# A change to a kernel

A Trainium2 kernel in raw Bass. Each change is traced through the code before it is run; then its result is given, and at the end why.

## The inputs

From the reference program:

~~~python
D_MODEL = 1024
BATCH = 1
SEQ = 256
DEPTH = 2
PLE_DIM = 256
FOX_HEADS = 8
FOX_HEAD_DIM = 64
FOX_WIDTH = FOX_HEADS * FOX_HEAD_DIM
Q_BLOCK = 128
POOL_WINDOWS = (2, 4, 8, 16)
POOL_GROUPS = 4
POOL_GROUP_DIM = 128
POOL_WIDTH = POOL_GROUPS * POOL_GROUP_DIM
GDN_HEADS = 4
GDN_HEAD_DIM = 128
GDN_WIDTH = GDN_HEADS * GDN_HEAD_DIM
GDN_CONV = 4
GDN_CHUNK = 64
N_BRANCHES = 3
IN_SPLITS = (3 * FOX_WIDTH, FOX_HEADS, POOL_WIDTH, 3 * GDN_WIDTH, GDN_HEADS, GDN_HEADS, GDN_WIDTH, N_BRANCHES * D_MODEL)
IN_WIDTH = sum(IN_SPLITS)
PEER_HEADS = 8
PEER_KEYS = 128
PEER_N_EXPERTS = PEER_KEYS * PEER_KEYS
PEER_QUERY_DIM = 256
PEER_HALF = PEER_QUERY_DIM // 2
PEER_TOPK = 16
PEER_TOKEN_BLOCK = 128
DEEPNORM_ALPHA = (2 * DEPTH) ** 0.25
DEEPNORM_BETA = (8 * DEPTH) ** -0.25
LN_EPS = 1e-5
RMS_EPS = 1e-6
L2_EPS = 1e-6
kernel_name = "hybrid_fox_pool_gdn_peer_deepnorm"
_drawn_inputs = setup_inputs
def setup_inputs(seed: int = 0) -> dict:
    key = jax.random.key(seed)
    ks = jax.random.split(key, 26)
    f32 = jnp.float32
    nrm = lambda k, shape, s: jax.random.normal(k, shape, f32) * s
    dt = jnp.exp(jax.random.uniform(ks[9], (DEPTH, GDN_HEADS), f32, math.log(1e-3), math.log(1e-1)))
    return {
        "x": nrm(ks[0], (BATCH, SEQ, D_MODEL), 1.0),
        "p": nrm(ks[1], (DEPTH, BATCH, SEQ, PLE_DIM), 1.0),
        "w_in": nrm(ks[2], (DEPTH, D_MODEL, IN_WIDTH), D_MODEL ** -0.5),
        "fox_fb": 3.0 + nrm(ks[3], (DEPTH, FOX_HEADS), 0.5),
        "pool_w": nrm(ks[4], (DEPTH, POOL_GROUPS, POOL_GROUP_DIM, POOL_GROUP_DIM), POOL_GROUP_DIM ** -0.5),
        "pool_scale": 1.0 + nrm(ks[5], (DEPTH, POOL_WIDTH), 0.1),
        "gdn_conv": nrm(ks[6], (DEPTH, GDN_CONV, 1, 3 * GDN_WIDTH), GDN_CONV ** -0.5),
        "gdn_a_log": jnp.log(jax.random.uniform(ks[7], (DEPTH, GDN_HEADS), f32, 1.0, 16.0)),
        "gdn_dt_bias": dt + jnp.log(-jnp.expm1(-dt)),
        "gdn_norm": 1.0 + nrm(ks[8], (DEPTH, GDN_HEAD_DIM), 0.05),
        "w_branch": nrm(ks[10], (DEPTH, N_BRANCHES, FOX_WIDTH, D_MODEL), FOX_WIDTH ** -0.5),
        "w_out": nrm(ks[11], (DEPTH, D_MODEL, D_MODEL), D_MODEL ** -0.5 * DEEPNORM_BETA),
        "ln1_g": 1.0 + nrm(ks[12], (DEPTH, D_MODEL), 0.05),
        "ln1_b": nrm(ks[13], (DEPTH, D_MODEL), 0.02),
        "peer_wq": nrm(ks[14], (DEPTH, D_MODEL, PEER_HEADS * PEER_QUERY_DIM), D_MODEL ** -0.5),
        "peer_k1": nrm(ks[15], (DEPTH, PEER_HEADS, PEER_KEYS, PEER_HALF), PEER_HALF ** -0.5),
        "peer_k2": nrm(ks[16], (DEPTH, PEER_HEADS, PEER_KEYS, PEER_HALF), PEER_HALF ** -0.5),
        "peer_u": nrm(ks[17], (DEPTH, PEER_N_EXPERTS, D_MODEL), D_MODEL ** -0.5),
        "peer_v": nrm(ks[18], (DEPTH, PEER_N_EXPERTS, D_MODEL), DEEPNORM_BETA),
        "ple_gate": nrm(ks[19], (DEPTH, D_MODEL, D_MODEL), D_MODEL ** -0.5),
        "ple_proj": nrm(ks[20], (DEPTH, PLE_DIM, D_MODEL), PLE_DIM ** -0.5 * DEEPNORM_BETA),
        "ln2_g": 1.0 + nrm(ks[21], (DEPTH, D_MODEL), 0.05),
        "ln2_b": nrm(ks[22], (DEPTH, D_MODEL), 0.02),
    }
def setup_inputs(seed=0):
    import zlib
    import numpy as np
    out = dict(_drawn_inputs(seed))
    spreads = {}
    factors = {}
    for name, (base, spread) in spreads.items():
        noise = np.random.default_rng([zlib.crc32(name.encode()), seed]).standard_normal(out[name].shape)
        drawn = base * np.exp(spread * noise) if base else spread * noise
        out[name] = __import__('jax').numpy.asarray(drawn.astype(out[name].dtype))
    for name, factor in factors.items():
        out[name] = (out[name] * factor).astype(out[name].dtype)
    return out
~~~

## The kernel

This version passes the check below. Parts that the changes do not touch are left out, as marked.

~~~python
from contextlib import ExitStack
import numpy as np
import concourse.bass as bass
from concourse import mybir
F32 = mybir.dt.float32
F32R = mybir.dt.float32r
U32 = mybir.dt.uint32
ALU = mybir.AluOpType
ACT = mybir.ActivationFunctionType
AX_X = mybir.AxisListType.X
P = 128
D = 1024
KT = D // P
T = 256
NB = T // P
DEPTH = 2
PLE = 256
FH, FD = 8, 64
GH, GD = 4, 128
CHUNK = 64
WINDOWS = (2, 4, 8, 16)
CONV = 4
BW = 512
EH, KEYS, TOPK = 8, 128, 16
NE = KEYS * KEYS
ALPHA = (2 * DEPTH) ** 0.25
LN_EPS, RMS_EPS, L2_EPS = 1e-5, 1e-6, 1e-6
MASKED = -1e30
LEVELS = 6
CAND_RUNS = ((0, 1, 16), (1, 1, 8), (2, 1, 5), (3, 1, 4), (4, 1, 3), (5, 3, 2), (8, 8, 1))
NCAND = sum(n * w for _, n, w in CAND_RUNS)
PIECE = 1024
RAWS, HIS = 7, 6
C_ID, C_TRI, C_ONES, C_BTRI, C_AFTER, C_ZERO, C_CMASK, C_DMASK = (i * P for i in range(8))
C_LEV = 8 * P
C_BAND = C_LEV + LEVELS * P
C_IOTA = C_BAND + 3 * 4 * P
C_SIGN = C_IOTA + 64
NCONST = C_SIGN + 16
Q_CONV, Q_PSC, Q_NORM = 0, 48, 52
Q_BIAS, Q_ALOG = 56, 72
Q_WS = 80
Q_PW = Q_WS + KT * 16
Q_PT = Q_PW + 512
NPARAM = Q_PT + 2 * T
RING = 8
RANKS = EH * TOPK
AHEAD = 2
SELECT_LINKS = 20
ROW_LINKS = TOPK
def steps():
    s = [("hT", b, q) for b in range(2) for q in range(2)]
    s += [("smallT",), ("pool", 0), ("pool", 1), ("small", 0), ("small", 1), ("softplus",)]
    s += [("gdn", 0, 0), ("gdn", 0, 1), ("cum", 0), ("cum", 1), ("cumT",)]
    s += [("gdn", 1, 0), ("gdn", 1, 1), ("gbc", 0), ("gbc", 1)]
    s += [("gdn", 2, 0), ("gdn", 2, 1), ("pooled", 0), ("pooled", 1), ("z", 0), ("z", 1)]
    s += [("poolmix", 0), ("poolmix", 1)]
    s += [("tr", 0, 0), ("tr", 1, 0), ("tr", 2, 0), ("fq", 0), ("fq", 1)]
    s += [("t4", k, 0) for k in range(4)]
    s += [("tr", 0, 1), ("tr", 1, 1), ("tr", 2, 1), ("fk", 0), ("fk", 1)]
    s += [("t4", k, 1) for k in range(4)]
    s += [("lt", 0), ("at", 0), ("lt", 1), ("at", 1), ("fv", 0), ("fv", 1), ("t0", 0), ("t0", 1)]
    fox = []
    for b in range(2):
        for hp in range(4):
            fox.append([("fs", b, hp, j) for j in range(2)])
            if hp:
                fox += [[("pt", b, hp - 1)], [("fo", b, hp - 1)]]
        fox += [[("pt", b, 3)], [("fo", b, 3)], [("foT", b)]]
    def gate(n):
        return [[("gate", n, c, b) for b in range(2)] for c in range(2)]
    def br(n):
        return [[("br", n, c, b) for b in range(2)] for c in range(2)]
    chain = []
    for lev in range(1, LEVELS):
        chain.append([("y", b, lev) for b in range(2)])
        chain.append([(k, b, lev) for b in range(2) for k in (("ty", "uy") if lev < LEVELS - 1 else ("uy",))])
    chain.append([("wT", 0), ("wT", 1)])
    for b in range(2):
        for c in range(2):
            chain.append([("vn", b, c)])
            chain.append([("o", b, c)] + ([("dS", b, c)] if (b, c) != (1, 1) else []))
        chain.append([("onorm", b)])
    fill = [sum(fox[i:i + 3], []) for i in range(0, len(fox), 3)] + gate(0) + gate(1) + br(0) + [[]] + br(1) + gate(2)[:1] + [[]] + gate(2)[1:]
    tail = [("oT", 0), ("oT", 1)]
    for i in range(max(len(chain), len(fill))):
        s += chain[i] if i < len(chain) else []
        s += fill[i] if i < len(fill) else []
    s += tail
    s += sum(br(2), [])
    s += [("mT", b, q) for b in range(2) for q in range(2)]
    s += [("out", 0, 0), ("out", 0, 1), ("out", 1, 0), ("ln1", 0), ("out", 1, 1), ("ln1", 1)]
    s += [("pp", 0, 0), ("h1T", 0, 0), ("h1T", 0, 1), ("pp", 1, 0), ("h1T", 1, 0), ("h1T", 1, 1), ("pp", 0, 1)]
    s += [("wqh", 0, 0), ("wq", 0, 0), ("pp", 1, 1), ("sc", 0, 0), ("sc", 1, 0), ("select", 0)]
    s += [("wqh", 0, 1), ("wq", 0, 1), ("sc", 0, 1), ("sc", 1, 1), ("texp", 0), ("select", 1)]
    s += [("wqh", 1, 0), ("wq", 1, 0), ("sc", 0, 2), ("sc", 1, 2), ("texp", 1)]
    s += [("pgw", 0, j) for j in range(4)] + [("pg", 0, 0), ("pg", 0, 1)]
    beside = {(hd - 3, 3): [("wqh", hd // 2, hd % 2)] for hd in range(3, EH)}
    beside |= {(hd - 3, 6): [("wq", hd // 2, hd % 2)] for hd in range(3, EH)}
    beside |= {(hd - 3, 9): [("sc", 0, hd), ("sc", 1, hd)] for hd in range(3, EH)}
    beside |= {(5, 3 + 3 * j): [("pgw", 1, j)] for j in range(4)}
    beside[5, 12] += [("pg", 1, 0), ("pg", 1, 1)]
    for r in range(EH):
        for i in range(TOPK):
            s += [("row", r, i)] + beside.get((r, i), [])
    s += [("ln2", 0), ("experts", 1), ("ln2", 1)]
    return s
NO_BANK = {"softplus", "onorm", "ln1", "ln2", "select", "texp", "wqh", "pgw", "row", "experts"}
STEPS = steps()
FILLS = [s for s in STEPS if s[0] not in NO_BANK]
NBANK = 6
# ... lines 112 to 137 left out
GROUPS = group_list()
GROUP_OF = {step: i for i, g in enumerate(GROUPS) for step in g[0]}
PIECES = [(i, j) for i, g in enumerate(GROUPS) for j in range(len(g[2]))]
SPLIT_PIECES = [(i, j) for i, j in PIECES if GROUPS[i][1]]
COUNTED = [(i, j) for i, j in PIECES if GROUPS[i][2][j] is None]
def dense_splits(lo):
    order = [i for i, g in enumerate(GROUPS) if g[1] and g[0][0][0] not in ("wq", "pg")]
    at = {}
    for a, b in zip(order, order[1:]):
        st = GROUPS[a][0]
        late = st[len(st) // 2] if lo else st[0]
        for j, step in enumerate((st[0], st[0], late, late)):
            at.setdefault(step, []).append((b, j))
    return at
def put_splits(at, step, places):
    for j, at_step in enumerate(places):
        at.setdefault(at_step, []).append((GROUP_OF[step], j))
def splits():
    at = dense_splits(False)
    put_splits(at, ("wq", 0, 0), (("out", 0, 1), ("out", 1, 1)))
    put_splits(at, ("wq", 0, 1), (("out", 1, 1), ("pp", 0, 0)))
    put_splits(at, ("wq", 1, 0), (("wq", 0, 1), ("wq", 0, 1)))
    put_splits(at, ("pg", 0, 0), (("wq", 1, 0), ("wq", 1, 0), ("sc", 0, 2), ("sc", 0, 2)))
    for hd in range(3, EH):
        put_splits(at, ("wq", hd // 2, hd % 2), [("row", hd - 3, i) for i in (0, 2)])
    put_splits(at, ("pg", 1, 0), [("row", 5, i) for i in (1, 4, 7, 10)])
    return at
def lo_splits():
    at = dense_splits(True)
    put_splits(at, ("wq", 0, 0), (("out", 1, 0), ("pp", 0, 1)))
    put_splits(at, ("wq", 0, 1), (("pp", 0, 1), ("pp", 0, 1)))
    put_splits(at, ("wq", 1, 0), (("wq", 0, 1), ("wq", 0, 1)))
    put_splits(at, ("pg", 0, 0), (("texp", 0), ("texp", 0), ("texp", 1), ("texp", 1)))
    for hd in range(3, EH):
        put_splits(at, ("wq", hd // 2, hd % 2), [("row", hd - 3, i) for i in (1, 3)])
    put_splits(at, ("pg", 1, 0), [("row", 5, i) for i in (2, 5, 8, 11)])
    return at
SPLIT_AT = splits()
LO_SPLIT_AT = lo_splits()
def build(nc, x, weights, params, lnrows, consts, experts, cum_rows, out):
    with ExitStack() as ctx:
        def sb(name, cols, dt=F32):
            return ctx.enter_context(nc.sbuf_tensor(name, [P, cols], dt))
        def sem(name):
            return ctx.enter_context(nc.semaphore(name))
        cst = sb("cst", NCONST)
# ... lines 184 to 186 left out
        def two_ways(name, cols):
            with nc.sbuf_tensor(name + "_r", [P, cols], F32R) as rounded:
                pass
            return sb(name, cols), rounded
# ... lines 191 to 198 left out
        def at(off, n):
            return arena[:, off:off + n]
# ... lines 201 to 227 left out
        DT = at(20492, 1024).rearrange("p (b n) -> p b n", b=2)
# ... lines 229 to 239 left out
        cand, candi = at(14656, NCAND), at(14720, NCAND)
        top, posf, idxf, texp = (at(14784 + 16 * i, 16) for i in range(4))
        eq = at(14848, TOPK * NCAND).rearrange("p (k c) -> p k c", k=TOPK)
        diag = at(17760, 512).rearrange("p (i n) -> p i n", i=4)
        emb_gate = at(18272, 2048).rearrange("p (b d) -> p b d", b=2)
        tiu = sb("tiu", 32, U32)[:, :].rearrange("p (s k) -> p s k", s=2)
        posu = sb("posu", TOPK, U32)
        idxu = sb("idxu", NB * RANKS, U32)
        stage = sb("stage", 16, U32)
        wts = sb("wts", NB * RANKS)
        wst, dots, gel, gw = sb("wst", 16), sb("dots", 16), sb("gel", 16), sb("gw", 16)
        tsum, trec = sb("tsum", 1), sb("trec", 1)
        smallT = at(6656, T)
        cumT = at(6656, T)
# ... lines 254 to 266 left out
        psum = ctx.enter_context(nc.psum_tensor("psum", [P, NBANK, 512], F32))
        acc = ctx.enter_context(nc.psum_tensor("acc", [P, D], F32))
        ident = cst[:, C_ID:C_ID + P]
        tri = cst[:, C_TRI:C_TRI + P]
        tri_ones = cst[:, C_TRI:C_TRI + 2 * P]
        ones = cst[:, C_ONES:C_ONES + P]
        btri = cst[:, C_BTRI:C_BTRI + P]
        after = cst[:, C_AFTER:C_AFTER + P]
        zero = cst[:, C_ZERO:C_ZERO + P]
        cmask = cst[:, C_CMASK:C_CMASK + P]
        dmask = cst[:, C_DMASK:C_DMASK + P]
        def lev(i):
            return cst[:, C_LEV + i * P:C_LEV + (i + 1) * P]
        def band(kind, g):
            return cst[:, C_BAND + (4 * kind + g) * P:][:, 0:P]
        def heads(ap, n=GH):
            return ap.rearrange("p (h d) -> p h d", h=n)
        def over(ap, n):
            return ap.unsqueeze(2).broadcast_to([ap.shape[0], ap.shape[1], n])
        def each(ap, n):
            return ap.unsqueeze(1).broadcast_to([ap.shape[0], n, ap.shape[1]])
        ident_in, consts_in, consts_back, out_sent = sem("ident_in"), sem("consts_in"), sem("consts_back"), sem("out_sent")
        x_in = [sem(f"x_in{b}") for b in range(NB)]
        params_in, ln_in = sem("params_in"), sem("ln_in")
        piece_in = [sem(f"piece_in{i}") for i in range(RAWS)]
        piece_used, w_hi_ready = sem("piece_used"), sem("w_hi_ready")
        w_lo_ready = sem("w_lo_ready")
        act_hi_ready, small_hi_ready, small_lo_ready = (sem(n) for n in ("act_hi_ready", "small_hi_ready", "small_lo_ready"))
        bank_filled = [sem(f"bank_filled{i}") for i in range(NBANK)]
        bank_drained = [sem(f"bank_drained{i}") for i in range(NBANK)]
        dve_step, act_step = sem("dve_step"), sem("act_step")
        sp_neg, sp_exp, sp_one, sp_ln, logs_ready = (sem(n) for n in ("sp_neg", "sp_exp", "sp_one", "sp_ln", "logs_ready"))
        ecum_ready, dt_ready, conv_ready, silu_ready = (sem(n) for n in ("ecum_ready", "dt_ready", "conv_ready", "silu_ready"))
        sq_ready, ss_ready, rs_ready = (sem(n) for n in ("sq_ready", "ss_ready", "rs_ready"))
        u_init, x1_ready, x_ready = (sem(n) for n in ("u_init", "x1_ready", "x_ready"))
        fmax_ready, fexp_ready = sem("fmax_ready"), sem("fexp_ready")
        cum_out, ckeys_in, cdiag_in, cmask_added = (sem(n) for n in ("cum_out", "ckeys_in", "cdiag_in", "cmask_added"))
        oss_ready, ors_ready, on_ready = (sem(n) for n in ("oss_ready", "ors_ready", "on_ready"))
        merged_ready, var_ready, rstd_ready = (sem(n) for n in ("merged_ready", "var_ready", "rstd_ready"))
        h1_ready, h2_ready = sem("h1_ready"), sem("h2_ready")
        top_ready, texp_ready, idx_ready = (sem(n) for n in ("top_ready", "texp_ready", "idx_ready"))
        slot_in = [sem(f"slot_in{i}") for i in range(RING)]
        idx_staged, wts_staged = sem("idx_staged"), sem("wts_staged")
        dot_ready, dot_used, diag_ready, row_used = (sem(n) for n in ("dot_ready", "dot_used", "diag_ready", "row_used"))
        acc_filled, acc_drained, base_ready = sem("acc_filled"), sem("acc_drained"), sem("base_ready")
        def place(L, step):
            n = L * len(FILLS) + FILLS.index(step)
            return n % NBANK, n // NBANK
        def bank(L, step):
            return psum[:, place(L, step)[0], :]
        def filled(L, step):
            b, use = place(L, step)
            return bank_filled[b], use + 1
        def drained(L, step):
            b, use = place(L, step)
            return bank_drained[b], use + 1
        def dense_consts(L):
            return (consts_back, 16 * L) if L else (consts_in, 16)
        def landed(L, n):
            return slot_in[n % RING], 16 * (L * NB * RANKS // RING + n // RING + 1)
        def loaded(L, piece):
            n = L * len(PIECES) + PIECES.index(piece)
            return piece_in[n % RAWS], 16 * (n // RAWS + 1)
        def used(L, piece):
            step = GROUPS[piece[0]][2][piece[1]]
            if step is None:
                return piece_used, L * len(COUNTED) + COUNTED.index(piece) + 1
            return filled(L, step)
        def raw_slot(L, piece):
            return (L * len(PIECES) + PIECES.index(piece)) % RAWS
        def split_number(L, piece):
            return L * len(SPLIT_PIECES) + SPLIT_PIECES.index(piece)
        def lo_ready(L, piece):
            return w_lo_ready, split_number(L, piece) + 1
        def split_at(L, step):
            return [(L, piece) for piece in SPLIT_AT.get(step, ())]
        def first_group(L):
            return [(L, (0, j)) for j in range(len(GROUPS[0][2]))] if L < DEPTH else []
        HI_STEPS = [st for st in FILLS if st[0] in ("hT", "h1T", "mT", "poolmix", "foT", "oT")]
        def hi_count(L, step):
            return L * len(HI_STEPS) + HI_STEPS.index(step) + 1
        def split_target(step):
            kind = step[0]
            if kind in ("hT", "h1T", "mT"):
                _, b, q = step
                return [hT[:, i, 4 * q:4 * q + 4, b * P:(b + 1) * P] for i in range(2)]
            if kind == "poolmix":
                return [brT[:, 0, i, 2 * step[1]:2 * step[1] + 2, :] for i in range(2)]
            b = step[1]
            return [brT[:, 1 if kind == "foT" else 0, i, :, b * P:(b + 1) * P] for i in range(2)]
        block = ctx.enter_context(nc.Block())
        @block.sync
        def _(sp):
            sp.dma_start(cst[:, C_ID:C_ID + P], consts[:, C_ID:C_ID + P]).then_inc(ident_in, 16)
            for b in range(NB):
                sp.dma_start(h[:, b, :], x[b * P:(b + 1) * P, :]).then_inc(x_in[b], 16)
            stream = [(L, piece) for L in range(DEPTH) for piece in PIECES]
            for n, (L, piece) in enumerate(stream):
                if n >= RAWS:
                    sp.wait_ge(*used(*stream[n - RAWS]))
                if n == 4:
                    sp.dma_start(cst[:, C_ID + P:], consts[:, C_ID + P:]).then_inc(consts_in, 16)
                cols = 512 if GROUPS[piece[0]][0][0][0] == "sc" else PIECE
                sp.dma_start(raw[:, n % RAWS, 0:cols], weights[L * len(PIECES) + PIECES.index(piece)][:, 0:cols]).then_inc(piece_in[n % RAWS], 16)
# ... lines 371 to 375 left out
        def _(pool):
# ... lines 377 to 379 left out
            for L in range(DEPTH):
                for step in STEPS:
# ... lines 382 to 390 left out
                    if step == ("at", 1):
# ... lines 392 to 397 left out
                        pool.wait_ge(cdiag_in, 16 * (L + 1))
                        nc.gpsimd.tensor_tensor(cdiag, cdiag, each(cmask, FH), ALU.add).then_inc(cmask_added, 1)
                        pool.wait_ge(ckeys_in, 16 * (L + 1))
                        nc.gpsimd.tensor_tensor(ckeys[:, :, P:T], ckeys[:, :, P:T], each(cmask, FH), ALU.add).then_inc(cmask_added, 1)
                    if kind == "y" and step[2] < LEVELS - 1:
                        _, b, l = step
                        pool.wait_ge(*dense_consts(L))
                        pool.wait_ge(*filled(L, step))
                        nc.gpsimd.tensor_tensor(heads(Xm[:, b, :]), heads(lt[:, b, :]), each(lev(l + 1), GH), ALU.mult).then_inc(x_ready, 1)
                    if step == ("select", 0):
                        pool.wait_ge(h1_ready, NB * (L + 1))
                        pool.dma_start(lnr[:, :], lnrows[L, 1]).then_inc(ln_in, 16)
                    if kind == "row":
                        _, r, i = step
                        n = r * TOPK + i
                        if i == 0:
                            pool.wait_ge(idx_ready, L * NB * EH + r + 1)
                        pool.wait_ge(row_used, L * NB * RANKS + n + 1)
                        nc.gpsimd.indirect_dma_start(
                            slots[n % RING][:, :], None, experts[:, :],
                            bass.IndirectOffsetOnAxis(idxu[:, n:n + 1], 0)).then_inc(slot_in[n % RING], 16)
                        if n == RANKS - 1 and L + 1 < DEPTH:
                            pool.wait_ge(*filled(L, ("pp", 1, 1)))
                            pool.dma_start(par[:, :], params[L + 1]).then_inc(params_in, 16)
                    if kind == "experts":
                        b = step[1]
                        n0 = (L * NB + b) * RANKS
                        with pool.Fori(0, EH) as r:
                            for i in range(TOPK):
                                pool.wait_ge(row_used, r * TOPK + (n0 + i + 1))
                                pool.nop(nofuse=True)
                                if i == 0:
                                    pool.wait_ge(idx_ready, r + ((L * NB + b) * EH + 1))
                                    pool.nop(nofuse=True)
                                if i % RING == 0:
                                    nc.gpsimd.tensor_copy(stage[:, i:i + RING], idxu[:, bass.ds(r * TOPK + (b * RANKS + i), RING)]).then_inc(idx_staged, 1)
                                    pool.wait_ge(idx_staged, r * 2 + (L * 2 * EH + i // RING + 1))
                                    pool.nop(nofuse=True)
                                nc.gpsimd.indirect_dma_start(
                                    slots[i % RING][:, :], None, experts[:, :],
                                    bass.IndirectOffsetOnAxis(stage[:, i:i + 1], 0)).then_inc(slot_in[i % RING], 16)
                    if kind == "ln2" and step[1] == 1 and L + 1 < DEPTH:
                        pool.wait_ge(acc_filled, NB * (L + 1))
                        pool.dma_start(cst[:, C_LEV:C_LEV + 2 * D], consts[:, C_LEV:C_LEV + 2 * D]).then_inc(consts_back, 16)
                        pool.wait_ge(h2_ready, NB * (L + 1))
                        pool.dma_start(lnr[:, :], lnrows[L + 1, 0]).then_inc(ln_in, 16)
# ... lines 444 to 447 left out
            def split(L, g, j):
                n = split_number(L, (g, j))
                pe.wait_ge(*lo_ready(L, (g, j)))
                return w_hi[:, n % HIS, :], w_lo[:, raw_slot(L, (g, j)), :]
            def whole(L, g, j):
                pe.wait_ge(*loaded(L, (g, j)))
                return raw[:, raw_slot(L, (g, j)), :]
            def read(L, g, j, last):
                if GROUPS[g][2][j] is None:
                    last.then_inc(piece_used, 1)
            def mm3(dst, left, right, start, stop):
                mm(dst, left[0], right[0], start=start, stop=False)
                mm(dst, left[0], right[1], start=False, stop=False)
                return mm(dst, left[1], right[0], start=False, stop=stop)
            def token_major(L, g, pieces, src, blocks, kt, uses):
                for j in pieces:
                    w = split(L, g, j)
                    for ps, b in blocks:
                        for i in range(2):
                            k = 2 * (j - pieces[0]) + i
                            last = mm3(ps, [src[:, i2, k, b * P:(b + 1) * P] for i2 in range(2)], [x[:, i * 512:(i + 1) * 512] for x in w], k == 0, k == kt - 1)
                        if j == pieces[-1]:
                            ends[b] = last
                    if uses and j != pieces[-1]:
                        read(L, g, j, last)
            def feature_half(L, g, ps, j, i):
                w = split(L, g, j)
                for k in range(KT):
                    last = mm3(ps[:, i * T:(i + 1) * T], [x[:, k * P:(k + 1) * P] for x in w], [hT[:, i2, k, :] for i2 in range(2)], k == 0, k == KT - 1)
                read(L, g, j, last)
                return last
            def feature_major(L, g, ps, p):
                feature_half(L, g, ps, 2 * p, 0)
                return feature_half(L, g, ps, 2 * p + 1, 1)
            def gate_piece(L, c, j, blocks):
                w = split(L, GROUP_OF["pg", c, 0], j)
                for ps, b in blocks:
                    for i in range(2):
                        k = 2 * j + i
                        ends[b] = mm3(ps, [hT[:, i2, k, b * P:(b + 1) * P] for i2 in range(2)], [x[:, i * 512:(i + 1) * 512] for x in w], k == 0, k == KT - 1)
                read(L, GROUP_OF["pg", c, 0], j, ends[1])
# ... lines 489 to 515 left out
                        def weigh(r, i, ends):
                            pe.wait_ge(diag_ready, r * TOPK + (n0 + i + 2))
                            pe.nop(nofuse=True)
                            for c in range(2):
                                last = mm(acc[:, c * 512:(c + 1) * 512], diag[:, i % 4, :], slots[i % RING][:, D + c * 512:D + (c + 1) * 512], start=False, stop=ends)
                            last.then_inc(acc_filled if ends else row_used, 1)
# ... lines 522 to 773 left out
        def _(act):
            AC = nc.scalar.activation
            links = [0]
            def link(ins, r=None):
                links[0] += 1
                ins.then_inc(act_step, 1)
                act.wait_ge(act_step, links[0] if r is None else r * ROW_LINKS + links[0])
                if r is not None:
                    act.nop(nofuse=True)
            def roots():
                nc.scalar.preload_act_table_set("natural_log_exp_and_others")
            def inv_sqrt(dst, src, tmp, ready):
                link(AC(tmp, src, ACT.Ln))
                AC(dst, tmp, ACT.Exp, scale=-0.5).then_inc(ready, 1)
            def split_hi(L, piece):
                n = split_number(L, piece)
                act.wait_ge(*loaded(L, piece))
                if n >= HIS:
                    m = n - HIS
                    act.wait_ge(*used(m // len(SPLIT_PIECES), SPLIT_PIECES[m % len(SPLIT_PIECES)]))
                AC(w_hi[:, n % HIS, :], raw[:, raw_slot(L, piece), :], ACT.Copy).then_inc(w_hi_ready, 1)
            act.sem_inc(dot_used, TOPK)
            for L in range(DEPTH):
                for step in STEPS:
# ... lines 798 to 828 left out
                    if kind == "onorm":
# ... lines 830 to 832 left out
                        continue
                    if kind == "texp":
                        act.wait_ge(top_ready, L * 2 * EH + step[1] + 1)
                        AC(texp, texp, ACT.Exp).then_inc(texp_ready, 1)
                        continue
                    if kind == "row":
                        _, r, i = step
                        n = r * TOPK + i
                        n0, g0 = L * NB * RANKS, L * NB * EH
                        if i == 0:
                            act.wait_ge(idx_ready, g0 + r + 1)
                        act.wait_ge(dot_ready, n0 + n + 1)
                        AC(gel[:, i:i + 1], dots[:, i:i + 1], ACT.Gelu).then_inc(dot_used, 1)
                        act.wait_ge(dot_used, n0 + n + 1 + TOPK)
                        link(AC(gw[:, i:i + 1], gel[:, i:i + 1], ACT.Copy, scale=wts[:, n:n + 1]))
                        act.wait_ge(row_used, n0 + n + RING - 3)
                        AC(diag[:, i % 4, :], ident, ACT.Copy, scale=gw[:, i:i + 1]).then_inc(diag_ready, 1)
                        if i == 12:
                            act.wait_ge(top_ready, g0 + r + AHEAD + 1)
                            AC(texp, texp, ACT.Exp).then_inc(texp_ready, 1)
                        continue
                    if kind == "experts":
                        n0 = (L * NB + step[1]) * RANKS
                        g0 = (L * NB + step[1]) * EH
                        b = step[1]
                        def head(r, beside, looped=True):
                            act.wait_ge(idx_ready, r + (g0 + 1))
                            act.nop(nofuse=True)
                            AC(wst[:, :], wts[:, bass.ds(r * TOPK + b * RANKS, TOPK)], ACT.Copy).then_inc(wts_staged, 1)
                            act.wait_ge(wts_staged, r + (L * EH + 1))
                            act.nop(nofuse=True)
                            for i in range(TOPK):
                                act.wait_ge(dot_ready, r * TOPK + (n0 + i + 1))
                                act.nop(nofuse=True)
                                AC(gel[:, i:i + 1], dots[:, i:i + 1], ACT.Gelu).then_inc(dot_used, 1)
                                act.wait_ge(dot_used, r * TOPK + (n0 + i + 1 + TOPK))
                                act.nop(nofuse=True)
                                link(AC(gw[:, i:i + 1], gel[:, i:i + 1], ACT.Copy, scale=wst[:, i:i + 1]), r if looped else None)
                                act.wait_ge(row_used, r * TOPK + (n0 + i + RING - 3))
                                act.nop(nofuse=True)
                                AC(diag[:, i % 4, :], ident, ACT.Copy, scale=gw[:, i:i + 1]).then_inc(diag_ready, 1)
                                if i == 12 and beside == "select":
                                    act.wait_ge(top_ready, r + (g0 + AHEAD + 1))
                                    act.nop(nofuse=True)
                                    AC(texp, texp, ACT.Exp).then_inc(texp_ready, 1)
                                if i == 2 and beside == "norm":
                                    roots()
                                    act.wait_ge(var_ready, L * 4 + 3)
                                    inv_sqrt(rstd[:, :], mv[:, 1:2], mv[:, 1:2], rstd_ready)
# ... lines 882 to 970 left out
                    elif kind in ("vn", "o"):
                        _, b, c = step
                        rows = slice(c * CHUNK, (c + 1) * CHUNK)
                        last = AC((vnew if kind == "vn" else om)[rows, b, :], ps[rows, :], ACT.Copy)
                    elif kind == "pt":
# ... lines 976 to 996 left out
                    if kind == "gdn" and step[2] == 1:
                        u = step[1]
                        act.wait_ge(conv_ready, 3 * L + u + 1)
                        AC(cT[:, 4 * u:4 * u + 4, :], cT[:, 4 * u:4 * u + 4, :], ACT.Silu).then_inc(silu_ready, 1)
        @block.vector
        def _(dve):
            TT, TS, STT, CP = nc.vector.tensor_tensor, nc.vector.tensor_scalar, nc.vector.scalar_tensor_tensor, nc.vector.tensor_copy
            links = [0]
            def link(ins, r=None):
                links[0] += 1
                ins.then_inc(dve_step, 1)
                dve.wait_ge(dve_step, links[0] if r is None else r * SELECT_LINKS + links[0])
                if r is not None:
                    dve.nop(nofuse=True)
            def select_head(L, g, r=None):
                link(CP(sl, scs_flat[:, bass.ds(g * 2 * KEYS, 2 * KEYS)].rearrange("p (s n) -> p s n", s=2)), r)
                for s in range(2):
                    last = nc.vector.max(tv[:, s, 0:8], sl[:, s, :])
                link(last, r)
                yield
                for s in range(2):
                    last = nc.vector.max_index(tiu[:, s, 0:8], tv[:, s, 0:8], sl[:, s, :])
                link(last, r)
                yield
                for s in range(2):
                    last = nc.vector.match_replace(sl[:, s, :], tv[:, s, 0:8], sl[:, s, :], -3e38)
                link(last, r)
                yield
                for s in range(2):
                    last = nc.vector.max(tv[:, s, 8:16], sl[:, s, :])
                link(last, r)
                yield
                for s in range(2):
                    last = nc.vector.max_index(tiu[:, s, 8:16], tv[:, s, 8:16], sl[:, s, :])
                link(last, r)
                link(CP(tif, tiu), r)
                link(TS(tif[:, 0, :], tif[:, 0, :], float(KEYS), None, ALU.mult), r)
                yield
                col = 0
                for a, n, w in CAND_RUNS:
                    for dst, src in ((cand, tv), (candi, tif)):
                        o_ = dst[:, col:col + n * w].rearrange("p (n w) -> p n w", n=n)
                        last = TT(o_, over(src[:, 0, a:a + n], w), each(src[:, 1, 0:w], n), ALU.add)
                    col += n * w
                link(last, r)
                yield
                link(nc.vector.max(top[:, 0:8], cand), r)
                yield
                link(nc.vector.max_index(posu[:, 0:8], top[:, 0:8], cand), r)
                yield
                link(nc.vector.match_replace(cand, top[:, 0:8], cand, -3e38), r)
                yield
                link(nc.vector.max(top[:, 8:16], cand), r)
                TS(texp, top, top[:, 0:1], None, ALU.subtract).then_inc(top_ready, 1)
                link(nc.vector.max_index(posu[:, 8:16], top[:, 8:16], cand), r)
                yield
                link(CP(posf, posu[:, :]), r)
                link(TT(eq, each(cst[:, C_IOTA:C_IOTA + NCAND], TOPK), over(posf, NCAND), ALU.is_equal), r)
                yield
                link(TT(eq, eq, each(candi, TOPK), ALU.mult), r)
                yield
                link(nc.vector.tensor_reduce(idxf, eq, AX_X, ALU.add), r)
                yield
                TS(idxu[:, bass.ds(g * TOPK, TOPK)], idxf, float(L * NE), None, ALU.add)
                n = L * 2 * EH + g + 1
                dve.wait_ge(texp_ready, n)
                dve.nop(nofuse=True)
                link(nc.vector.tensor_reduce(tsum[:, :], texp, AX_X, ALU.add), r)
                link(nc.vector.reciprocal(trec[:, :], tsum[:, :]), r)
                TS(wts[:, bass.ds(g * TOPK, TOPK)], texp, trec[:, 0:1], None, ALU.mult).then_inc(idx_ready, 1)
            def norm(src, r, b, n, ready):
                nc.vector.bn_stats(bst[:, 0:6], src[:, 0:512])
                link(nc.vector.bn_stats(bst[:, 6:12], src[:, 512:1024]))
                yield
                link(nc.vector.bn_aggr(mv[:, :], bst[:, :]))
                TS(mv[:, 1:2], mv[:, 1:2], LN_EPS, None, ALU.add).then_inc(var_ready, 1)
                yield
                last = STT(r, src, mv[:, 0:1], lnr[:, 0:D], ALU.subtract, ALU.mult)
                link(last)
                yield
                dve.wait_ge(rstd_ready, n)
                STT(h[:, b, :], r, rstd[:, 0:1], lnr[:, D:2 * D], ALU.mult, ALU.add).then_inc(ready, 1)
            def layer_norm(src, r, b, n, ready):
                for _ in norm(src, r, b, n, ready):
                    pass
            def split_lo(L, piece):
                n, s = split_number(L, piece), raw_slot(L, piece)
                dve.wait_ge(w_hi_ready, n + 1)
                TT(w_lo[:, s, :], raw[:, s, :], w_hi[:, n % HIS, :].bitcast(F32), ALU.subtract).then_inc(w_lo_ready, 1)
            dve.sem_inc(diag_ready, 1)
            for L in range(DEPTH):
                for step in STEPS:
# ... lines 1089 to 1094 left out
                    if kind == "softplus":
                        dve.wait_ge(*drained(L, ("small", 1)))
                        dve.wait_ge(consts_in, 16)
                        link(TT(spy, sm[:, :, 0:12], each(cst[:, C_SIGN:C_SIGN + 12], 2), ALU.mult))
                        STT(spz, spy, -1.0, spy, ALU.mult, ALU.min).then_inc(sp_neg, 1)
                        nc.vector.memset(cin[:, :, 0:3], 0.0)
                        dve.wait_ge(sp_exp, 3 * (L + 1))
                        TS(spb, spb, 1.0, None, ALU.add)
                        TS(spu, spe, 1.0, None, ALU.add).then_inc(sp_one, 1)
                        dve.wait_ge(sp_one, L + 1)
                        nc.vector.reciprocal(beta, spb)
                        link(TS(spz, spu, -1.0, 0.0, ALU.add, ALU.is_equal))
                        link(STT(spd, spu, -1.0, spz, ALU.add, ALU.add))
                        link(nc.vector.reciprocal(spd, spd))
                        link(TT(spd, spd, spe, ALU.mult))
                        dve.wait_ge(sp_ln, L + 1)
                        link(TT(spz, spl, spz, ALU.add))
                        link(TT(spd, spd, spz, ALU.mult))
                        link(STT(logs, spy, 0.0, spd, ALU.max, ALU.add))
                        STT(logs[:, :, 8:12], logs[:, :, 8:12], -1.0, each(aexp[:, :], 2), ALU.mult, ALU.mult).then_inc(logs_ready, 1)
                        continue
                    if kind == "onorm":
# ... lines 1117 to 1119 left out
                        link(TT(heads(osq), o, o, ALU.mult))
                        link(nc.vector.tensor_reduce(oss[:, b, :], heads(osq), AX_X, ALU.add))
                        TS(oss[:, b, :], oss[:, b, :], 1.0 / GD, RMS_EPS, ALU.mult, ALU.add).then_inc(oss_ready, 1)
                        dve.wait_ge(ors_ready, L * NB + b + 1)
                        link(TT(o, o, over(ors[:, b, :], GD), ALU.mult))
                        TT(o, o, heads(zs[:, b, :]), ALU.mult).then_inc(on_ready, 1)
                        continue
# ... lines 1127 to 1154 left out
                    if kind == "row":
# ... lines 1156 to 1161 left out
                        slot = slots[n % RING]
                        nc.vector.tensor_tensor_reduce(slot[:, 0:D], slot[:, 0:D], h[:, 0, :], 1.0, 0.0, ALU.mult, ALU.add, dots[:, i:i + 1]).then_inc(dot_ready, 1)
                        if i == 0:
                            if r + AHEAD < EH:
# ... lines 1166 to 1174 left out
                    if kind == "experts":
                        b = step[1]
                        n0 = (L * NB + b) * RANKS
                        def head(r, beside, looped):
                            choose = iter(())
                            if beside == "select":
                                choose = select_head(L, r + (b * EH + AHEAD), r if looped else None)
                            elif beside == "norm":
                                choose = norm(base[:, 0, :], base[:, 0, :], 0, L * 4 + 3, h2_ready)
                            for i in range(TOPK):
                                dve.wait_ge(dot_used, r * TOPK + (n0 + i + 1))
                                dve.wait_ge(slot_in[i % RING], r * 32 + (n0 // RING + i // RING + 1) * 16)
                                dve.nop(nofuse=True)
                                nc.vector.tensor_tensor_reduce(slots[i % RING][:, 0:D], slots[i % RING][:, 0:D], h[:, b, :], 1.0, 0.0, ALU.mult, ALU.add, dots[:, i:i + 1]).then_inc(dot_ready, 1)
                                next(choose, None)
                                if beside == "split" and i % 3 == 2 and i // 3 < len(first_group(L + 1)):
                                    split_lo(*first_group(L + 1)[i // 3])
                            for _ in choose:
                                pass
# ... lines 1194 to 1234 left out
                    elif kind == "cum":
                        b = step[1]
                        dve.wait_ge(*filled(L, step))
                        TS(cneg[:, b, :], ps[:, 0:12], -1.0, None, ALU.mult)
                        CP(cpos[:, b, :], ps[:, 8:16]).then_inc(done, 1)
                    elif kind == "gbc":
                        b = step[1]
# ... lines 1242 to 1248 left out
                    elif kind == "tr":
                        _, k3, b = step
                        if k3 < 2:
# ... lines 1252 to 1254 left out
                            link(nc.vector.tensor_reduce(ssq[:, b, cols], heads(sq), AX_X, ALU.add))
                            TS(ssq[:, b, cols], ssq[:, b, cols], L2_EPS, None, ALU.add).then_inc(ss_ready, 1)
                            if k3 == 0:
                                dve.wait_ge(ecum_ready, L * NB + b + 1)
# ... lines 1259 to 1276 left out
                    elif kind == "lt":
# ... lines 1278 to 1283 left out
                        link(TT(heads(Um[:, b, :]), heads(lt[:, b, :]), each(lev(0), GH), ALU.mult))
                        TT(heads(Xm[:, b, :]), heads(lt[:, b, :]), each(lev(1), GH), ALU.mult).then_inc(x1_ready, 1)
                        TT(heads(Um[:, b, :]), heads(Um[:, b, :]), each(ident, GH), ALU.add).then_inc(u_init, 1)
                    elif kind == "at":
                        b = step[1]
# ... lines 1289 to 1306 left out
                    elif kind == "fs":
# ... lines 1308 to 1318 left out
                        if j:
                            dve.wait_ge(*drained(L, ("fs", b, hp, 0)))
                            dve.wait_ge(*drained(L, step))
                            nc.vector.tensor_reduce(fmax[:, b, 2 * hp:2 * hp + 2], fE[:, hp % 2, :, 0:w], AX_X, ALU.max, negate=True).then_inc(fmax_ready, 1)
                    elif kind == "fo":
                        _, b, hp = step
# ... lines 1325 to 1328 left out
                        dve.wait_ge(*filled(L, step))
                        TT(fo[:, hp * P:(hp + 1) * P].rearrange("p (j d) -> p j d", j=2), ps[:, 0:P].rearrange("p (j d) -> p j d", j=2), over(frs[:, b, 2 * hp:2 * hp + 2], FD), ALU.mult).then_inc(done, 1)
                    elif kind == "br":
                        _, n, c, b = step
# ... lines 1333 to 1383 left out
def k_tiles(w):
    k, n = w.shape
    return w.reshape(k // P, P, n).transpose(1, 0, 2).reshape(P, -1)
def kernel(x, p, w_in, fox_fb, pool_w, pool_scale, gdn_conv, gdn_a_log, gdn_dt_bias, gdn_norm, w_branch, w_out,
# ... lines 1388 to 1406 left out
    for L in range(DEPTH):
        def put(step, w, by_tile=False):
            g = GROUP_OF[step]
            n = L * len(PIECES) + PIECES.index((g, 0))
            for j in range(len(GROUPS[g][2])):
                pieces[n + j] = k_tiles(w[:, j * P:(j + 1) * P]) if by_tile else k_tiles(w[j * 2 * P:(j + 1) * 2 * P])
# ... lines 1413 to 1446 left out
    args = [nc.dram_tensor(n + "_dram", a.shape, F32, kind="ExternalInput").ap() for n, a in arrays.items()]
    cum_rows = nc.dram_tensor("cum_dram", (DEPTH, FH, T), F32, kind="Internal").ap()
    out = nc.dram_tensor("out_dram", (T, D), F32, kind="ExternalOutput").ap()
# ... lines 1450 to 1453 left out
~~~

## The check

Each version is built for the chip and then run in the instruction-level simulator with its race detector on. The run must end, and the outputs must be finite and agree with the reference within bounds. A version can fail by a data race, a semaphore race, a deadlock, NaN or inf, wrong values, a read of memory that it has not written, or a refusal by the build. The simulator fills memory that was never written with NaN and refuses most reads of bytes that still belong to an earlier tile.

## Change 1, to the kernel above

~~~diff
--- before.py
+++ after.py
@@ -46,7 +46,8 @@
 RING = 8
 RANKS = EH * TOPK
 AHEAD = 2
-SELECT_LINKS = 20
+SELECT_LINKS = 24
+HALF = TOPK // 2
 ROW_LINKS = TOPK
 def steps():
     s = [("hT", b, q) for b in range(2) for q in range(2)]
@@ -304,7 +305,7 @@
         oss_ready, ors_ready, on_ready = (sem(n) for n in ("oss_ready", "ors_ready", "on_ready"))
         merged_ready, var_ready, rstd_ready = (sem(n) for n in ("merged_ready", "var_ready", "rstd_ready"))
         h1_ready, h2_ready = sem("h1_ready"), sem("h2_ready")
-        top_ready, texp_ready, idx_ready = (sem(n) for n in ("top_ready", "texp_ready", "idx_ready"))
+        top_ready, texp_ready, idx_ready, wts_ready = (sem(n) for n in ("top_ready", "texp_ready", "idx_ready", "wts_ready"))
         slot_in = [sem(f"slot_in{i}") for i in range(RING)]
         idx_staged, wts_staged = sem("idx_staged"), sem("wts_staged")
         dot_ready, dot_used, diag_ready, row_used = (sem(n) for n in ("dot_ready", "dot_used", "diag_ready", "row_used"))
@@ -410,8 +411,8 @@
                     if kind == "row":
                         _, r, i = step
                         n = r * TOPK + i
-                        if i == 0:
-                            pool.wait_ge(idx_ready, L * NB * EH + r + 1)
+                        if i % HALF == 0:
+                            pool.wait_ge(idx_ready, 2 * (L * NB * EH + r) + i // HALF + 1)
                         pool.wait_ge(row_used, L * NB * RANKS + n + 1)
                         nc.gpsimd.indirect_dma_start(
                             slots[n % RING][:, :], None, experts[:, :],
@@ -426,8 +427,8 @@
                             for i in range(TOPK):
                                 pool.wait_ge(row_used, r * TOPK + (n0 + i + 1))
                                 pool.nop(nofuse=True)
-                                if i == 0:
-                                    pool.wait_ge(idx_ready, r + ((L * NB + b) * EH + 1))
+                                if i % HALF == 0:
+                                    pool.wait_ge(idx_ready, r * 2 + (2 * (L * NB + b) * EH + i // HALF + 1))
                                     pool.nop(nofuse=True)
                                 if i % RING == 0:
                                     nc.gpsimd.tensor_copy(stage[:, i:i + RING], idxu[:, bass.ds(r * TOPK + (b * RANKS + i), RING)]).then_inc(idx_staged, 1)
@@ -840,7 +841,7 @@
                         n = r * TOPK + i
                         n0, g0 = L * NB * RANKS, L * NB * EH
                         if i == 0:
-                            act.wait_ge(idx_ready, g0 + r + 1)
+                            act.wait_ge(wts_ready, g0 + r + 1)
                         act.wait_ge(dot_ready, n0 + n + 1)
                         AC(gel[:, i:i + 1], dots[:, i:i + 1], ACT.Gelu).then_inc(dot_used, 1)
                         act.wait_ge(dot_used, n0 + n + 1 + TOPK)
@@ -856,7 +857,7 @@
                         g0 = (L * NB + step[1]) * EH
                         b = step[1]
                         def head(r, beside, looped=True):
-                            act.wait_ge(idx_ready, r + (g0 + 1))
+                            act.wait_ge(wts_ready, r + (g0 + 1))
                             act.nop(nofuse=True)
                             AC(wst[:, :], wts[:, bass.ds(r * TOPK + b * RANKS, TOPK)], ACT.Copy).then_inc(wts_staged, 1)
                             act.wait_ge(wts_staged, r + (L * EH + 1))
@@ -1008,6 +1009,14 @@
                 dve.wait_ge(dve_step, links[0] if r is None else r * SELECT_LINKS + links[0])
                 if r is not None:
                     dve.nop(nofuse=True)
+            def numbers(L, g, half, r):
+                ks = slice(half * HALF, (half + 1) * HALF)
+                link(CP(posf[:, ks], posu[:, ks]), r)
+                link(TT(eq[:, ks, :], each(cst[:, C_IOTA:C_IOTA + NCAND], HALF), over(posf[:, ks], NCAND), ALU.is_equal), r)
+                yield
+                link(TT(eq[:, ks, :], eq[:, ks, :], each(candi, HALF), ALU.mult), r)
+                link(nc.vector.tensor_reduce(idxf[:, ks], eq[:, ks, :], AX_X, ALU.add), r)
+                TS(idxu[:, bass.ds(g * TOPK + half * HALF, HALF)], idxf[:, ks], float(L * NE), None, ALU.add).then_inc(idx_ready, 1)
             def select_head(L, g, r=None):
                 link(CP(sl, scs_flat[:, bass.ds(g * 2 * KEYS, 2 * KEYS)].rearrange("p (s n) -> p s n", s=2)), r)
                 for s in range(2):
@@ -1041,29 +1050,21 @@
                 link(last, r)
                 yield
                 link(nc.vector.max(top[:, 0:8], cand), r)
-                yield
                 link(nc.vector.max_index(posu[:, 0:8], top[:, 0:8], cand), r)
                 yield
+                yield from numbers(L, g, 0, r)
                 link(nc.vector.match_replace(cand, top[:, 0:8], cand, -3e38), r)
-                yield
                 link(nc.vector.max(top[:, 8:16], cand), r)
                 TS(texp, top, top[:, 0:1], None, ALU.subtract).then_inc(top_ready, 1)
                 link(nc.vector.max_index(posu[:, 8:16], top[:, 8:16], cand), r)
                 yield
-                link(CP(posf, posu[:, :]), r)
-                link(TT(eq, each(cst[:, C_IOTA:C_IOTA + NCAND], TOPK), over(posf, NCAND), ALU.is_equal), r)
-                yield
-                link(TT(eq, eq, each(candi, TOPK), ALU.mult), r)
-                yield
-                link(nc.vector.tensor_reduce(idxf, eq, AX_X, ALU.add), r)
-                yield
-                TS(idxu[:, bass.ds(g * TOPK, TOPK)], idxf, float(L * NE), None, ALU.add)
+                yield from numbers(L, g, 1, r)
                 n = L * 2 * EH + g + 1
                 dve.wait_ge(texp_ready, n)
                 dve.nop(nofuse=True)
                 link(nc.vector.tensor_reduce(tsum[:, :], texp, AX_X, ALU.add), r)
                 link(nc.vector.reciprocal(trec[:, :], tsum[:, :]), r)
-                TS(wts[:, bass.ds(g * TOPK, TOPK)], texp, trec[:, 0:1], None, ALU.mult).then_inc(idx_ready, 1)
+                TS(wts[:, bass.ds(g * TOPK, TOPK)], texp, trec[:, 0:1], None, ALU.mult).then_inc(wts_ready, 1)
             def norm(src, r, b, n, ready):
                 nc.vector.bn_stats(bst[:, 0:6], src[:, 0:512])
                 link(nc.vector.bn_stats(bst[:, 6:12], src[:, 512:1024]))
~~~

### Trace

1. Hunks in order.
- Constants: `SELECT_LINKS` goes from 20 to 24; `HALF = 8` is new.
- Semaphores: `wts_ready` is added.
- Pool `row`: waits on `idx_ready` at i = 0 and 8, with doubled counts.
- Pool `experts`: the same, inside the loop.
- ACT `row` and `head`: the wait on `idx_ready` becomes one on `wts_ready`.
- DVE: the new generator `numbers` works on half of `posf`, `eq`, `idxf` and `idxu`, and increments `idx_ready`.
- DVE `select_head`: calls `numbers` twice, loses several `yield`s, and ends by incrementing `wts_ready`.

2. Does 24 match the number of links? The links are:
- `sl` copy 1, max 2, max_index 3, match_replace 4, max 5, max_index 6, `tif` copy 7, `TS` 8, candidates 9;
- max of `cand` 10 and max_index 11;
- `numbers` half 0: 12 to 15;
- match_replace 16, max 17, max_index 18;
- `numbers` half 1: 19 to 22;
- `tsum` 23 and `trec` 24.

The old list had 20 by the same count. The looped wait `r * SELECT_LINKS + links[0]` therefore stays consistent.

3. Are the doubled `idx_ready` counts right? Head g of layer L adds two increments, so half f of it is number 32L + 2g + f + 1. Row r in block 0 waits for `2 * (L * NB * EH + r) + i // HALF + 1` = 32L + 2r + f + 1, which matches with g = r. In block 1, g = 8 + r, and `r * 2 + (2 * (L * NB + b) * EH + i // HALF + 1)` gives 32L + 16 + 2r + f + 1. At L = 0, r = 0, f = 1 that is 18, the second increment of head 8. `stage[:, 8:16]` is copied only after the wait for half 1. These close.

4. Is `wts_ready` counted right? There is one increment per head, and ACT waits for `g0 + r + 1`, with g0 = 16L or 16L + 8. The semaphore starts anew, so head 0 waits for 1. The printed lines that consumed `wts` through `idx_ready` are both moved. Other uses of `idx_ready` in left-out lines cannot be judged.

5. Is half 0's data complete when it is used? `posu[:, 0:8]` is linked before `numbers(L, g, 0, r)`. `candi` is written at link 9, and `match_replace` changes only `cand`. The `posf` copy, the `eq` comparison, the multiplication and the reduction are each linked, so the same-engine read-after-write, which the Trainium skill says the DRAIN does not make safe, has a wait each time.

`TS(idxu[...])` reads `idxf[:, ks]` after link 15 or 22. The next writer of that `idxf` half comes many links later. `over(posf[:, ks], NCAND)` gives [P, 8, 50] and `eq[:, ks, :]` has the same shape. NCAND = 16 + 8 + 5 + 4 + 3 + 6 + 8 = 50. The operands of this comparison are fp32 in SBUF and legal as before. No fault here.

6. What do the moved `yield`s do to the interleave? In `head` of `experts`, each trip runs the dot product and then `next(choose, None)`, so `next` number k runs at i = k - 1. The yields of the old generator were:
- y1 max, y2 max_index, y3 match_replace, y4 max, y5 `TS` on `tif`, y6 candidates;
- y7 max, y8 max_index, y9 match_replace, y10 second max_index;
- y11 `eq` comparison, y12 multiplication, y13 reduction.

`next` 14, at i = 13, reached `dve.wait_ge(texp_ready, n)`.

The yields of the new one are:
- y1 to y6 as before;
- y7 after max plus max_index;
- y8 inside `numbers` half 0;
- y9 after the second max_index;
- y10 inside `numbers` half 1.

Nothing yields after y10 before `dve.wait_ge(texp_ready, n)`. `next` 11, at i = 10, therefore issues the multiplication, the reduction, the second `idxu` write and then that wait.

7. Who supplies that `texp_ready`, and when? Take block b, looped head r with `beside == "select"`. The generator is for g = r + b * EH + AHEAD, and it waits for n = 16L + r + 8b + 3. ACT in the same head has `if i == 12 and beside == "select"`, then a wait for `top_ready` of `r + (g0 + AHEAD + 1)`, which is the same 16L + 8b + r + 3. Only then does `AC(texp, texp, ACT.Exp).then_inc(texp_ready, 1)` run. Earlier `texp` increments serve earlier heads, one each, so the count before it is one short.

8. Can ACT reach i = 12 while the Vector engine waits at i = 10? ACT's trip for i = 11 begins with `act.wait_ge(dot_ready, r * TOPK + (n0 + i + 1))`, which needs the dot product of i = 11. That `tensor_tensor_reduce` sits behind the `texp_ready` wait in the Vector engine's program: `next` at i = 10 must finish before trip i = 11 is issued. A wait in an engine's own stream holds everything behind it, and no other printed line increments `dot_ready` for that row.

With n0 = 0 and r = 0, for instance, dots 0 to 10 raise the count to 11. ACT does its rows up to i = 10 and then waits for 12. The Vector engine waits for `texp_ready` 3 while the value is 2. Neither can move. Pool and PE then run out of `row_used` and `diag_ready` and stop too.

9. Does the stall already occur in the earlier `row` steps? ACT there exponentiates at `if i == 12` for head r + AHEAD, with the same n = r + 3 at L = 0. The Vector lines that start and advance the generator there (partly 1156 to 1174) are left out. If they advance it once per row, the stall is at r = 0, i = 10. If not, the printed `experts` head still has the closed cycle.

10. Do the `("select", 0)` and `("select", 1)` steps survive? ACT's `("texp", 0)` needs only `top_ready`, which is incremented before the `texp_ready` wait. No dot product stands between, so the change adds no cycle there.

11. Weighing. Counts, shapes, link total and half-index dependencies agree. The removed yields bring the `texp_ready` wait from i = 13 to i = 10, ahead of the dot products of i = 11 and 12 that ACT must consume before it raises that semaphore. This depends on program order alone, so it holds on every schedule. No race was found that would be met before it. The forecast is a deadlock between the Vector engine and ACT in the first head that selects beside its rows.

Verdict before the run: it deadlocks (chance of passing: 4 in 100).

### Result

The version deadlocked.

~~~text
DeadlockException: Deadlock detected!
simulate(): machine quiescent with 42 timeline(s) still parked — deadlock:
  core 0 I-13643: parked on SemWait { wait: SyncWait { sync_type: semaphore, id: 165, ant_name: Some("texp_ready"), wait_mode: sem_ge_imm, wait_value: Some(3), wait_reg: None }, receive_overhead_ns: 11 }
  core 0 I-248: parked on SemWait { wait: SyncWait { sync_type: semaphore, id: 115, ant_name: Some("piece_used"), wait_mode: sem_ge_imm, wait_value: Some(57), wait_reg: None }, receive_overhead_ns: 0 }
  core 0 I-4309: parked on SemWait { wait: SyncWait { sync_type: semaphore, id: 180, ant_name: Some("diag_ready"), wait_mode: sem_ge_imm, wait_value: Some(13), wait_reg: None }, receive_overhead_ns: 29 }
[cut]
~~~

## Trying a fix

Steps 6 to 8 found it; step 9's `row` case is the likely site. I-13643 waits for `texp_ready` 3, head 2's count, and I-4309 for `diag_ready` 13, row 11's count. The wait needs 13 yields before it again. The message is cut.

~~~diff
--- before.py
+++ after.py
@@ -1016,4 +1016,5 @@
                 yield
                 link(TT(eq[:, ks, :], eq[:, ks, :], each(candi, HALF), ALU.mult), r)
+                yield
                 link(nc.vector.tensor_reduce(idxf[:, ks], eq[:, ks, :], AX_X, ALU.add), r)
                 TS(idxu[:, bass.ds(g * TOPK + half * HALF, HALF)], idxf[:, ks], float(L * NE), None, ALU.add).then_inc(idx_ready, 1)
@@ -1055,4 +1056,5 @@
                 yield from numbers(L, g, 0, r)
                 link(nc.vector.match_replace(cand, top[:, 0:8], cand, -3e38), r)
+                yield
                 link(nc.vector.max(top[:, 8:16], cand), r)
                 TS(texp, top, top[:, 0:1], None, ALU.subtract).then_inc(top_ready, 1)
~~~

`numbers` now yields twice per half, so the generator yields 13 times before `texp_ready`, which returns to i = 13, after the dot product of i = 12. `top_ready` comes at i = 10, before ACT needs it, and half 0's `idx_ready` at i = 9. The 24 links and all counts stay. What remains is a left-out user of `idx_ready`, or a race that the deadlock hid; neither is visible in the printed lines. Chance of passing: 88 in 100.

The patched version passed the check.

The run confirms that restoring thirteen yields ends the deadlock, and showed no race behind it; the patched version was not run on a chip. The patch cures the fault and gives up one trip: half 0's `idx_ready` comes at i = 9, not 8. "The wait needs 13 yields" is too strong: twelve put it at i = 12, after that trip's dot product. In the `row` steps the forecast's trips rest on left-out lines. In the `experts` head, ACT's exponential could instead move from `i == 12` to i = 10 or earlier, since the dot product of i = 10 is issued before the wait; i = 11 would still deadlock. That was not run.

## Why change 1 failed

The deciding rule is program order within an engine, read from the code: a wait holds back the dot products issued after it, so it must not come before one that its supplier still needs. The old spacing of the yields protected these lines. A chip would hang too (not run): the Trainium skill names an unsatisfiable set of semaphore waits as a usual cause of hangs.

The trace in hindsight. The forecast was right. Steps 6 to 8 decided it.

Step 8 is false where its example for the `experts` head reads "With n0 = 0 and r = 0". `steps()` prints only `("experts", 1)`, so there n0 is 128 in layer 0 and the awaited `texp_ready` is 11. The numbers n0 = 0 and 3 belong to the `row` steps.

Step 9 rested on left-out lines and stayed conditional; the message points to its first case. The patched version keeps the counts of steps 2 to 5, and its pass supports them.

To carry over. When generator yields that pace one engine's work between another's inputs are merged or removed, recount at which trip each semaphore wait in the generator is issued, and check that its supplier needs nothing issued after it.
